# A change to a kernel

A Trainium2 kernel in raw Bass. Each change is traced through the code before it is run; then its result is given, and at the end why.

## The inputs

From the reference program:

~~~python
D_MODEL = 1024
BATCH = 1
SEQ = 512
DEPTH = 2
HEAD_DIM = 64
N_Q_HEADS = 8
N_KV_HEADS = 2
GQA_GROUP = N_Q_HEADS // N_KV_HEADS
WINDOW = 128
ROPE_THETA = 10000.0
RET_HEADS = 4
RET_QK_DIM = 128
RET_V_DIM = 2 * RET_QK_DIM
RET_CHUNK = 128
RET_THETA = 10000.0
D_FF = 4 * D_MODEL
EPS = 1e-6
ATT_Q = N_Q_HEADS * HEAD_DIM
ATT_KV = N_KV_HEADS * HEAD_DIM
RET_QK = RET_HEADS * RET_QK_DIM
RET_V = RET_HEADS * RET_V_DIM
SPLIT_SIZES = (ATT_Q, ATT_KV, ATT_KV, RET_QK, RET_QK, RET_V, RET_V, D_MODEL, D_MODEL)
W_IN = sum(SPLIT_SIZES)
SPLIT_POINTS = tuple(int(v) for v in np.cumsum(SPLIT_SIZES)[:-1])
GRID_W = 64
CTX_LEN = 256
D_MIX = D_MODEL
D_MLSTM = D_MIX // 2
D_NA = D_MIX - D_MLSTM
H_MLSTM = D_MLSTM // HEAD_DIM
H_NA = D_NA // HEAD_DIM
N_GATE = 4 * H_MLSTM
D_IN = 4 * D_MLSTM + 3 * D_NA + N_GATE
MLSTM_CHUNK = 64
NA_ROWS_MAX = 8
NA_COLS = 16
D_FF_2 = 4 * D_MODEL
N_MOD = 6
ROPE_BASE = 10000.0
F_BIAS_LO = 3.0
F_BIAS_HI = 6.0
_drawn_inputs = setup_inputs
def setup_inputs(seed=0):
    out = dict(first_inputs(seed))
    for name, value in second_inputs(seed + 1).items():
        if name != "x":
            out[name + "_2"] = value
    return out
def setup_inputs(seed=0):
    import zlib
    import numpy as np
    out = dict(_drawn_inputs(seed))
    spreads = {}
    factors = {'sinks': 6.938,
     'norm1_g_2': 5.777,
     'mlstm_norm_g_2': 8.0,
     'rpb_2': 8.0,
     'norm2_g_2': 4.381,
     'final_g_2': 2.844}
    for name, (base, spread) in spreads.items():
        noise = np.random.default_rng([zlib.crc32(name.encode()), seed]).standard_normal(out[name].shape)
        drawn = base * np.exp(spread * noise) if base else spread * noise
        out[name] = jnp.asarray(drawn.astype(out[name].dtype))
    for name, factor in factors.items():
        out[name] = (out[name] * factor).astype(out[name].dtype)
    return out
~~~

## The kernel

This version passes the check below. Parts that the changes do not touch are left out, as marked.

~~~python
P = 128
D_MODEL, SEQ, DEPTH = 1024, 512, 2
KT = D_MODEL // P
HALF_KT = KT // 2
TT = SEQ // P
D_FF = 4 * D_MODEL
QUARTERS = D_FF // D_MODEL
EPS = 1e-6
HEAD = 64
WINDOW = 128
ATT_HEADS, ATT_GROUPS = 8, 2
ATT_Q, ATT_KV = 512, 128
RET_HEADS, RET_QK, RET_V = 4, 128, 256
CTX = 256
ALL = CTX + SEQ
ST = ALL // P
# ... lines 17 to 27 left out
BLOCK_FF, HALF_BLOCKS = 4, D_FF // 512 - 2
# ... lines 29 to 42 left out
def weight_stream(inp):
    import numpy as np
    def block(w, rows, cols):
        return w[np.asarray(rows)][:, np.asarray(cols)].reshape(-1, P, len(cols)).transpose(1, 0, 2)
# ... lines 47 to 61 left out
    def mlp_by_sevens(up, down):
        tile(up, 0)
        for b in range(HALF_BLOCKS):
            for t in range(1, BLOCK_FF + 1):
                tile(up, (b * BLOCK_FF + t) * P)
            rows = [np.concatenate([np.arange(t * P, (t + 1) * P) for t in (b * BLOCK_FF + e, b * BLOCK_FF + e + 2)]) for e in range(2)]
            for m in range(0, KT, 2):
                put(*[block(down, rows[e], np.arange(t * P, (t + 1) * P)) for t in (m, m + 1) for e in range(2)])
# ... lines 70 to 75 left out
    at = np.cumsum([0, ATT_Q, ATT_KV, ATT_KV, RET_HEADS * RET_QK, RET_HEADS * RET_QK,
                    RET_HEADS * RET_V, RET_HEADS * RET_V, D_MODEL])
    for l in range(DEPTH):
# ... lines 79 to 90 left out
        rows = np.concatenate(pair)
        for t in range(0, 8, 2):
            put(*[block(inp["w_a"][l], rows, np.arange(m * P, (m + 1) * P)) for m in (t, t + 1)])
# ... lines 94 to 105 left out
        first = {"q": 0, "k": 512, "v": 1024, "o": 1536, "nq": 2048, "nk": 2560, "nv": 3072}
# ... lines 107 to 149 left out
def hybrid_then_dit(nc, dram, out):
# ... lines 151 to 153 left out
    F, R = mybir.dt.float32, mybir.dt.float32r
# ... lines 155 to 158 left out
    def sb(name, at, shape, dt=F):
# ... lines 160 to 179 left out
    SMALL = VECS + 4 * N_VEC + 24
    gain_mix = sb("gain_mix", SMALL, [KT])
    sink_now = sb("sink_now", SMALL + 32, [2, ATT_HEADS])
# ... lines 183 to 186 left out
    tiny = sb("tiny", SMALL + 1088, [2, 16])
# ... lines 188 to 199 left out
    U = DYN + 32 * KB
    aq = sb("aq", U, [4, SEQ])
    ak = sb("ak", U + 8 * KB, [SEQ])
    av = sb("av", U + 10 * KB, [TT, ATT_KV])
    pt_sb = sb("pt_sb", U + 12 * KB, [2, 2, 2, P])
    s_sb = sb("s_sb", 16 * KB, [2, 2, 2 * WINDOW])
    p_sb = sb("p_sb", U + 32 * KB, [2, 2, 2 * WINDOW])
    o_hi = sb("o_hi", U + 16 * KB, [4, SEQ], R)
    o_lo = sb("o_lo", U + 24 * KB, [4, SEQ], R)
# ... lines 209 to 302 left out
    x_spill = nc.dram_tensor("x_spill", [P, KT, SEQ], F, kind="Internal").ap()
    cx_spill = nc.dram_tensor("cx_spill", [P, KT, CTX], F, kind="Internal").ap()
    m_spill = nc.dram_tensor("m_spill", [2, H2, ALL], F, kind="Internal").ap()
    wq_spill = nc.dram_tensor("wq_spill", [2, H2, ALL], F, kind="Internal").ap()
    RET_COL = [0, 512, 896, 1152, 1280]
    ctx = ExitStack()
    with ctx:
        ps = ctx.enter_context(nc.psum_tensor("ps", [P, 8, SEQ], F))
# ... lines 311 to 318 left out
        hi_ready, lo_ready, chunk_used = sem("hi_ready"), sem("lo_ready"), sem("chunk_used")
# ... lines 320 to 331 left out
        sc_ready, s_done, mx_done, nm_ready = sem("sc_ready"), sem("s_done"), sem("mx_done"), sem("nm_ready")
        exp_done, den_done, p_ready, pt_ready = sem("exp_done"), sem("den_done"), sem("p_ready"), sem("pt_ready")
        pt_copied, pv_ready, ohi_ready, olo_ready = sem("pt_copied"), sem("pv_ready"), sem("ohi_ready"), sem("olo_ready")
# ... lines 335 to 337 left out
        tanh_ready, sl_ready, rr_ready, rhi_ready, rlo_ready = sem("tanh_ready"), sem("sl_ready"), sem("rr_ready"), sem("rhi_ready"), sem("rlo_ready")
        t12_ready, mx_ready, mhi_ready, mlo_ready = sem("t12_ready"), sem("mx_ready"), sem("mhi_ready"), sem("mlo_ready")
        v2_ready, uhi_ready, ulo_ready = sem("v2_ready"), sem("uhi_ready"), sem("ulo_ready")
        ct_ready, cs_ready, ada_sum, ada_used = sem("ct_ready"), sem("cs_ready"), sem("ada_sum"), sem("ada_used")
# ... lines 342 to 348 stand in the diff
        sq_c_added, sq_c_used, both_a, both_v, diag_c_ready, rb_c_ready = \
            sem("sq_c_added"), sem("sq_c_used"), sem("both_a"), sem("both_v"), sem("diag_c_ready"), sem("rb_c_ready")
        sq_2_added, sum_by_set, rb_f_ready = sem("sq_2_added"), sem("sum_by_set"), sem("rb_f_ready")
        part_sums, parts_hi, parts_free = sem("part_sums"), sem("parts_hi"), sem("parts_free")
# ... lines 353 to 374 left out
        X, C = slice(CTX, ALL), slice(0, CTX)
# ... lines 376 to 468 left out
        def _(sp):
# ... lines 470 to 486 left out
            for h in range(2):
                half = slice(h * CTX, (h + 1) * CTX)
                for k in range(KT):
                    sp.wait_ge(xf_done, (h + 1) * KT + (k + 1))
                    sp.dma_start(out[:, k, half], x[:, k, half]).then_inc(stored, 16)
            sp.wait_ge(stored, 2 * KT * 16)
        @block.gpsimd
        def _(pool):
            def lower(g, j):
                pool.wait_ge(hi_ready, g * RING + (j + 1))
                for a in range(0, KT * P, LOWER):
                    c = slice(a, a + LOWER)
                    last = nc.gpsimd.tensor_tensor(w_lo[:, j, c], w_raw[:, j % RAW, c], w_hi[:, j, c].bitcast(F), ALU.subtract)
                last.then_inc(lo_ready, 1)
            def mlstm(L, first, g0):
                heads = (ST - first) * 2
# ... lines 503 to 521 left out
                def level(hp, part):
                    c = cols[:, (1, 2)[part], (0, heads)[part]:(heads, 2 * heads)[part]]
                    one = hs[:, hp % 2, first:ST, :, :].rearrange("p t e d -> p (t e) d")
                    pool.wait_ge(ln_v, (L * PAIRS + hp) * 4 + (2, 4)[part])
                    nc.gpsimd.tensor_tensor(one, one, c.rearrange("p (t o) -> p t o", o=1).broadcast_to([P, heads, HEAD]),
# ... lines 527 to 558 left out
            def lower_parts(g, j, pair):
                pool.wait_ge(parts_hi, pair + 1)
                for a in range(0, 3 * QUAD, LOWER):
                    c = slice(a, a + LOWER)
                    last = nc.gpsimd.tensor_tensor(s_lo[j][:, c], s_raw[:, c], s_hi[j][:, c].bitcast(F), ALU.subtract)
# ... lines 564 to 598 left out
        def _(pe):
# ... lines 600 to 610 left out
            def first_chunk(g, j, n):
# ... lines 612 to 618 left out
                last.then_inc(chunk_used, 1)
            def half(j, e):
                for k in range(e * KT // 2, (e + 1) * KT // 2):
                    w = slice(k * P, (k + 1) * P)
                    nc.tensor.matmul(ps[:, j, :], w_hi[:, j, w], h_hi[:, k, :], start=(k == 0), stop=False)
                    nc.tensor.matmul(ps[:, j, :], w_hi[:, j, w], h_lo[:, k, :], start=False, stop=False)
                    last = nc.tensor.matmul(ps[:, j, :], w_lo[:, j, w], h_hi[:, k, :], start=False, stop=(k == KT - 1))
                return last
            def chunk(g, j, rhs_hi, rhs_lo, pads=0):
                arrive(g, j, pads)
                product(g, j, ps[:, j, :], rhs_hi, rhs_lo).then_inc(chunk_used, 1 + pads)
# ... lines 630 to 654 left out
            with pe.Fori(0, DEPTH) as l:
# ... lines 656 to 664 left out
                chunk(g0 + G_KV, 1, h_hi, h_lo, pads=2)
                transposed(g0 + G_KV, 1)
                arrive(g0 + G_RET, 0)
                half(0, 0)
# ... lines 669 to 692 stand in the diff
                        return
                    pe.wait_ge(rz_ready, l * N_ATT + (c + 1))
                    for t in range(TT):
                        last = nc.tensor.transpose(ps[:, c % RING, t * P:(t + 1) * P], stage[:, c % 2, t * P:(t + 1) * P], ident)
                    last.then_inc(rturn_ready, 1)
                pe.wait_ge(c1_loaded, 16)
                pe.wait_ge(rb_copied, 2 * l + 1)
                scores(0)
                scores(1)
# ... lines 702 to 708 stand in the diff
                        half(j, 0)
                    if u >= 1:
                        finish(u - 1)
                    pe.wait_ge(p_ready, l * N_ATT + (u + 1))
# ... lines 713 to 722 left out
                    if c < N_ATT:
                        half(j, 1).then_inc(chunk_used, 1)
# ... lines 725 to 741 left out
                def ret_inner(h):
# ... lines 743 to 745 left out
                    elif h == 1:
                        pe.wait_ge(olo_ready, l * N_ATT + N_ATT)
# ... lines 748 to 773 left out
                half(0, 0)
                ret_squares(RET_HEADS - 1)
                half(0, 1).then_inc(chunk_used, 1)
# ... lines 777 to 786 left out
                for j in range(RING):
                    arrive(g0 + G_WA, j)
                    product(g0 + G_WA, j, ps[:, j, :], o_hi, o_lo, range(0, 4))
                    pe.wait_ge(sl_ready, l * KT + 2 * j + 2)
                    product(g0 + G_WA, j, ps[:, 4 + j, :], o_hi, o_lo, range(4, 8)).then_inc(chunk_used, 1)
# ... lines 792 to 796 left out
                with pe.Fori(0, 2) as i:
                    for j in range(RING):
# ... lines 799 to 806 left out
                        last.then_inc(chunk_used, 1)
# ... lines 808 to 815 left out
                def down(q):
                    with pe.Fori(0, 2) as i:
                        for j in range(RING):
# ... lines 819 to 825 left out
                            last.then_inc(chunk_used, 1)
# ... lines 827 to 903 left out
            def normed(g, j, need_ctx):
# ... lines 905 to 907 left out
                last.then_inc(chunk_used, 1)
            def first_normed(g, need_ctx, n):
# ... lines 910 to 915 left out
                for k in range(KT):
                    pe.wait_ge(hlo_ready, tiles_at(n, second) + k + 1)
                    for j in range(RING - 1):
                        last = block_2(ps[:, j, :] if need_ctx else ps[:, j, CTX:SEQ], j, k, c_hi[:, k, :], c_lo[:, k, :], second)
                        if k == KT - 1:
                            last.then_inc(chunk_used, 1)
                normed(g, RING - 1, need_ctx)
            def hidden_chunk(g, j, done, need_ctx):
# ... lines 924 to 927 left out
                last.then_inc(chunk_used, 1)
# ... lines 929 to 941 left out
            def down_by_sevens(L, b, g, need_ctx):
# ... lines 943 to 964 left out
                def fourth(m):
                    pe.wait_ge(seventh_read, sevenths(L, b, m, 7))
                    seventh(SEVEN_BANKS[m][0], down_at(g, m)[1], True, 3, 6, wide, False).then_inc(chunk_used, 1)
# ... lines 968 to 1026 left out
            def hidden_last(g, L, n, need_ctx):
# ... lines 1028 to 1038 left out
                for j in range(RING - 2, RING):
# ... lines 1040 to 1047 left out
                    last.then_inc(chunk_used, 1)
# ... lines 1049 to 1054 left out
            def attention(L, need_ctx, first, g0):
                def blocks(p):
                    return 2 * KT if has_ctx(p, need_ctx) and (L, p) != (1, 2) else KT
                def parts(p, a):
# ... lines 1059 to 1069 left out
                    if a + 4 == end:
                        last.then_inc(chunk_used, 1)
# ... lines 1072 to 1101 left out
                for k in range(KT):
                    pe.wait_ge(hlo_ready, tiles_at(FIRST_MOD + 2 * L, X) + k + 1)
                    for p in range(2):
                        last = one_block(p, k)
                        if k == KT - 1:
                            last.then_inc(chunk_used, 1)
# ... lines 1108 to 1148 left out
            def neighborhood(L, need_ctx, g0, parts, finish):
# ... lines 1150 to 1153 left out
                def scores(u):
# ... lines 1155 to 1165 left out
                    if t == 0:
                        keys = [kn[r, hp, X].rearrange("p (s k) -> p s k", k=P)[:, 0:TT:TT - 1, :] for r in halves]
                    else:
                        keys = [kn[r, hp, at - P:at + P] for r in halves]
# ... lines 1170 to 1185 left out
                def weighted(u):
# ... lines 1187 to 1190 left out
                    if u and t == 0:
                        pe.wait_ge(olo_ready, DEPTH * N_ATT + L * H2 + group(u, units, need_ctx))
                    local = [] if c else [CT, CT + TT - 1] if t == 0 else [CT + t - 1, CT + t]
                    tiles = local + list(range(CT))
                    for s, tile in enumerate(tiles):
                        for e in range(2):
                            rows = slice(e * HEAD, (e + 1) * HEAD)
                            if c:
                                bank = ps[rows, 7, t * P:(t + 1) * P]
                            elif t == 0:
                                bank = edge_queries(ps[rows, 7, :])
                            else:
                                bank = ps[rows, 7, t * P - P // 2:t * P + P // 2]
# ... lines 1204 to 1206 left out
                def out_block(c, k, part, bank=None):
# ... lines 1208 to 1211 left out
                    else:
                        pe.wait_ge(olo_ready, DEPTH * N_ATT + L * H2 + (k - 3) * (2 if need_ctx else 1))
# ... lines 1214 to 1238 left out
                for i, u in enumerate(rest):
                    if u + 1 < len(units):
                        scores(u + 1)
                    if i:
                        share = early[(i - 1) * len(early) // (len(rest) - 1):i * len(early) // (len(rest) - 1)]
                        for c, k, part in share:
# ... lines 1245 to 1249 left out
                            if (c, k, part) == early[0]:
                                last.then_inc(chunk_used, 3)
# ... lines 1252 to 1261 left out
                if L == 0:
                    pe.wait_ge(olo_ready, DEPTH * N_ATT + H2)
                    pe.wait_ge(both_v, 4)
                    nc.tensor.matmul(ps[:, 7, :], ones, diag_f[:, :, :].rearrange("p t q -> p (t q)"), start=True, stop=True).then_inc(rb_f_ready, 1)
                for c in range(2):
                    for part in both:
                        last = out_block(c, KT - 1, part)
                    last.then_inc(chunk_used, 1)
                for c in range(2, KT - 2):
# ... lines 1271 to 1280 left out
                    last.then_inc(chunk_used, 1)
# ... lines 1282 to 1288 left out
                for c in range(KT - 2, KT):
# ... lines 1290 to 1298 left out
                    last.then_inc(chunk_used, 1)
# ... lines 1300 to 1312 left out
            def mlstm_scores(L, v, first, roped):
# ... lines 1314 to 1323 left out
                for i in range(n):
                    at = slice((t0 + i) * P, (t0 + i + 1) * P)
                    for e in range(2):
                        rows = slice(e * HEAD, (e + 1) * HEAD)
                        last = nc.tensor.matmul(ps[:, 3 + e, i * P:(i + 1) * P], km[rows, hp, at], qm[rows, hp, at], start=True, stop=True)
                last.then_inc(ms_ready, 1)
            def mlstm_additions(L, hp):
# ... lines 1331 to 1334 left out
                for t in range(ST):
                    at = t % 3 * 2 * (HEAD + 1)
                    for e in range(2):
                        rows = slice(e * HEAD, (e + 1) * HEAD)
                        last = nc.tensor.matmul(ps[rows, (3 if hp else 5) + t // 3, at:at + 2 * (HEAD + 1)], k_tok[:, t, rows],
                                                wv[:, t, e, :, :], start=True, stop=True)
                last.then_inc(ds_ready, 1)
            def mlstm_results(L, v, first):
# ... lines 1343 to 1349 left out
                for d in range(2):
                    for i in range(n):
# ... lines 1352 to 1354 left out
                        for e in range(2):
                            rows = slice(e * HEAD, (e + 1) * HEAD)
                            query = qm[rows, hp, t * P:(t + 1) * P] if d else q_w[rows, f, i * P:(i + 1) * P]
                            last = nc.tensor.matmul(ps[:, 5 + e, at:at + HEAD + 1], query, state[rows, t, d, :],
# ... lines 1359 to 1407 left out
        def _(act):
            def split(g, j):
                act.wait_ge(chunk_used, g * RING + (j + 1))
                act.wait_ge(raw_ready[j % RAW], g * 32 + 16 * (RING // RAW + 1 + j // RAW))
                nc.scalar.activation(w_hi[:, j, :], w_raw[:, j % RAW, :], ACT.Copy).then_inc(hi_ready, 1)
# ... lines 1413 to 1418 left out
            def spread_copy(n):
                act.wait_ge(rb_ready, n + 1)
                nc.scalar.activation(rb_now[:, :], ps[:, 5, :], ACT.Copy).then_inc(rb_copied, 1)
# ... lines 1422 to 1424 left out
            def first_split(j):
                act.wait_ge(raw_ready[j % RAW], 16 * (1 + j // RAW))
                nc.scalar.activation(w_hi[:, j, :], w_raw[:, j % RAW, :], ACT.Copy).then_inc(hi_ready, 1)
# ... lines 1428 to 1437 left out
            with act.Fori(0, DEPTH) as l:
                g0 = l * G1
                def to_stage(g, j):
                    act.wait_ge(chunk_used, g * RING + (j + 1))
                    nc.scalar.activation(stage[:, j % 2, :], ps[:, j, :], ACT.Copy).then_inc(bank_read[j], 1)
# ... lines 1443 to 1461 left out
                def probabilities_by_key(u):
                    n = units[u][0]
                    act.wait_ge(pt_ready, l * N_ATT + (u + 1))
                    if u >= 2:
                        act.wait_ge(pv_ready, l * N_ATT + (u - 1))
                    b = slice(0 if n else 1, 2)
                    nc.scalar.activation(pt_sb[:, u % 2, b, :, :],
# ... lines 1469 to 1479 stand in the diff
                    if c >= 2:
                        act.wait_ge(bank_read[(j + 2) % RING], g + (3 if j >= 2 else 2))
                    nc.scalar.activation(stage[:, c % 2, :], ps[:, j, :], ACT.Copy).then_inc(rz_ready, 1)
                    if c == N_ATT - 2:
# ... lines 1484 to 1489 left out
                for u in range(N_ATT):
                    wide = 2 * P if units[u][0] else P
                    act.wait_ge(nm_ready, l * N_ATT + (u + 1))
                    for e in range(2):
                        nc.scalar.activation(p_sb[:, u % 2, e, 0:wide], s_sb[:, u % 2, e, 0:wide], ACT.Exp,
                                             bias=tiny[:, u % 2, e:e + 1], accum_out=tiny[:, u % 2, 4 + e:5 + e])
                    nc.scalar.activation(tiny[:, u % 2, 6:8], tiny[:, u % 2, 2:4], ACT.Exp).then_inc(exp_done, 1)
# ... lines 1497 to 1509 left out
                for h in range(RET_HEADS):
                    act.wait_ge(inner_ready, l * RET_HEADS + (h + 1))
                    b = 4 + 2 * (h % 2)
                    for e in range(2):
                        nc.scalar.activation(r_raw[:, 2 * h + e, :], ps[:, b + e, :], ACT.Copy).then_inc(rcopy_done, 1)
# ... lines 1515 to 1520 left out
                with act.Fori(0, 2) as i:
                    g = g0 + i + G_RG
                    for j in range(RING):
# ... lines 1524 to 1527 left out
                        nc.scalar.activation(r_hi[:, ds(i * 4 + j, 1), :].rearrange("p o t -> p (o t)"), tmp_2[:, j % 2, :], ACT.Copy).then_inc(rhi_ready, 1)
                for j in range(RING):
                    act.wait_ge(chunk_used, (g0 + G_WA) * RING + (j + 1))
                    nc.scalar.activation(y_a[:, 2 * j, :], ps[:, j, :], ACT.Copy)
                    nc.scalar.activation(y_a[:, 2 * j + 1, :], ps[:, 4 + j, :], ACT.Copy).then_inc(bank_read[j], 1)
                    split(g0 + G_WA, j)
                with act.Fori(0, 2) as i:
                    for m in range(RING):
# ... lines 1536 to 1543 left out
                        nc.scalar.activation(mix_hi[:, ds(i * 4 + m, 1), :].rearrange("p o t -> p (o t)"), tmp_2[:, m % 2, :], ACT.Copy).then_inc(mhi_ready, 1)
# ... lines 1545 to 1566 left out
                def up_one(q, i, j):
                    g = g0 + q * 4 + i + G_MLP
                    act.wait_ge(chunk_used, g * RING + (j + 1))
# ... lines 1570 to 1572 left out
                    nc.scalar.activation(u_hi[:, ds(i * 4 + j, 1), :].rearrange("p o t -> p (o t)"), tmp[:, j % 2, :], ACT.Copy).then_inc(uhi_ready, 1)
# ... lines 1574 to 1695 left out
            def gate_columns(L):
# ... lines 1697 to 1699 left out
                nc.scalar.activation(key_t[:, :, :, :], key[:, :, :, 0:H2], ACT.Copy)
                nc.scalar.activation(wkey_t[:, :, :, :], weight[:, :, 0:2, 0:H2], ACT.Copy).then_inc(key_copied, 1)
            def attention(L, need_ctx, first, g0):
                heads = (ST - first) * 2
                def take(p, then_split=True):
# ... lines 1705 to 1707 left out
                    act.wait_ge(chunk_used, g * RING + (j + 1))
# ... lines 1709 to 1716 left out
                    if kind in ("q", "k"):
                        if has_ctx(p, need_ctx):
                            nc.scalar.activation((qm if kind == "q" else km)[:, hp, C], c_bank, ACT.Copy)
                        nc.scalar.activation(zm[:, z % 2, X], x_bank, ACT.Copy).then_inc(bank_read[j], 1)
                    elif kind == "v":
                        nc.scalar.activation(zm[:, z % 2, C], c_bank, ACT.Copy)
                        nc.scalar.activation(zm[:, z % 2, X], x_bank, ACT.Copy).then_inc(z_ready, 1)
                    elif kind == "nv":
# ... lines 1725 to 1727 left out
                        nc.scalar.activation(zn[:, C], c_bank, ACT.Copy)
                        nc.scalar.activation(zn[:, X].rearrange("p (c r) -> p c r", r=GRID_ROWS),
                                             x_bank.rearrange("p (r c) -> p c r", c=GRID_W), ACT.Copy).then_inc(z_ready, 1)
# ... lines 1731 to 1734 left out
                    elif kind in ("nq", "nk"):
                        dst = qn if kind == "nq" else kn
                        if has_ctx(p, need_ctx):
                            nc.scalar.activation(dst[:, hp, C], c_bank, ACT.Copy)
                        one, bank = by_column(dst[:, hp, X]), by_row(x_bank)
                        if kind == "nq":
                            nc.scalar.activation(one[:, :, 0:2 * EDGE].rearrange("p r (a c) -> p r a c", a=2),
                                                 bank.rearrange("p r (a c) -> p r a c", c=EDGE)[:, :, 0:GRID_W // EDGE:GRID_W // EDGE - 1, :], ACT.Copy)
                            one, bank = one[:, :, 2 * EDGE:GRID_W], bank[:, :, EDGE:GRID_W - EDGE]
                        nc.scalar.activation(one, bank, ACT.Copy).then_inc(bank_read[j], 1)
# ... lines 1745 to 1761 left out
                def keys_by_token(hp):
# ... lines 1763 to 1765 left out
                    nc.scalar.activation(k_tok[:, :, :].rearrange("p t d -> p (t d)"), ps[:, 3:5, :].rearrange("p b t -> p (b t)")[:, 0:ALL],
                                         ACT.Copy, scale=HEAD ** -0.5).then_inc(ktok_copied, 1)
# ... lines 1768 to 1770 left out
                def deviation(hp):
                    act.wait_ge(ln_v, (L * PAIRS + hp) * 4 + 3)
                    nc.scalar.activation(cols[:, 2, 0:heads], cols[:, 1, heads:2 * heads], ACT.Sqrt, bias=eps[:, 0:1], scale=1.0 / HEAD).then_inc(ln_a, 1)
                def upper(hp):
                    act.wait_ge(yu_ready, L * 4 + (hp + 1))
                    nc.scalar.activation(ym_hi[:, hp, first * P:ALL], qm[:, hp, first * P:ALL], ACT.Copy).then_inc(yhi_ready, 1)
# ... lines 1777 to 1835 left out
                def context_scores(u):
# ... lines 1837 to 1842 left out
                    nc.scalar.activation(sn[:, u % 2, :, NA_KEYS:NA_KEYS + CTX], ps[:, 3:5, NA_KEYS:NA_KEYS + CTX], ACT.Copy,
                                         scale=HEAD ** -0.5).then_inc(nsc_done, 1)
                def by_key(u):
# ... lines 1846 to 1849 left out
                    nc.scalar.activation(pn[:, :, 0:wide], ps[:, 5:7, 0:wide], ACT.Copy).then_inc(pt_copied, 1)
                def output_upper(u):
                    hp, c, t = units[u]
                    act.wait_ge(pv_ready, unit0 + (u + 1))
                    if c:
                        nc.scalar.activation(yn_hi[hp][:, C], ps[:, 7, 0:CTX], ACT.Copy).then_inc(ohi_ready, 1)
                        return
                    nc.scalar.activation(by_row(yn_hi[hp][:, X]), by_column(ps[:, 7, :]), ACT.Copy).then_inc(ohi_ready, 1)
                    if hp + 2 < H2 // 2:
                        load_bias(L, hp + 2)
                for u, (hp, c, t) in enumerate(units):
# ... lines 1861 to 1869 left out
                    act.wait_ge(nm_ready, unit0 + (u + 1))
                    for e in range(2):
                        last = nc.scalar.activation(sn[:, u % 2, e, lo:NA_KEYS + CTX], sn[:, u % 2, e, lo:NA_KEYS + CTX], ACT.Exp,
                                                    bias=tiny[:, u % 2, e:e + 1], accum_out=tiny[:, u % 2, 2 + e:3 + e])
# ... lines 1874 to 1892 left out
            for L in range(DEPTH):
# ... lines 1894 to 1907 left out
                def up_2(q):
                    with act.Fori(0, 2) as i:
                        g = g0 + q * 4 + i + G_UP
                        for j in range(RING):
                            act.wait_ge(chunk_used, g * RING + (j + 1))
# ... lines 1913 to 1917 left out
                            nc.scalar.activation(u2_hi[:, ds(i * 4 + j, 1), lo:ALL].rearrange("p o t -> p (o t)"), hf_2[:, j % 2, lo:ALL], ACT.Copy).then_inc(uhi_ready, 1)
                def split_parts(g, j, pair):
                    act.wait_ge(chunk_used, g * RING + (j + 1))
                    act.wait_ge(part_sums, pair * 4 + 4)
                    nc.scalar.activation(s_hi[j][:, :], s_raw[:, :], ACT.Copy).then_inc(parts_hi, 1)
                    nc.scalar.activation(w_hi[:, j, :], w_raw[:, j % RAW, :], ACT.Copy).then_inc(hi_ready, 1)
                def tokens_upper(L, b, e):
                    n, wide = sums_of(L, b, e), wide_half(need_ctx)
                    act.wait_ge(token_sums, n * 4 + 2)
                    nc.scalar.activation(t_hi[:, e, 1:4, 0:wide], hid[:, wide:4 * wide].rearrange("p (q t) -> p q t", q=3), ACT.Copy).then_inc(tokens_hi, 1)
                    act.wait_ge(token_sums, n * 4 + 4)
                    nc.scalar.activation(t_hi[:, e, 5:7, 0:wide], t_sum[:, 1:3, 0:wide], ACT.Copy).then_inc(tokens_hi, 1)
                def tokens_upper_first(L, b, e):
                    n, wide = sums_of(L, b, e), wide_half(need_ctx)
                    act.wait_ge(v2_ready, b * BLOCK_FF + (squares_before(L) + 2 * e + 1))
                    nc.scalar.activation(t_hi[:, e, 0, 0:wide], hid[:, 0:wide], ACT.Copy).then_inc(tokens_hi, 1)
                    act.wait_ge(token_sums, n * 4 + 1)
                    nc.scalar.activation(t_hi[:, e, 4, 0:wide], t_sum[:, 0, 0:wide], ACT.Copy).then_inc(tokens_hi, 1)
                def positive(g, j):
                    at = j % 2 * 2 * wide_half(need_ctx)
                    act.wait_ge(chunk_used, g * RING + (j + 1))
# ... lines 1939 to 1964 left out
                def mlp_by_sevens(L, g):
# ... lines 1966 to 1971 left out
                    for i in range(KT):
# ... lines 1973 to 1979 left out
                        nc.scalar.activation(u2_hi[:, i, lo:ALL], hid[:, i % 2 * two:(i % 2 + 1) * two], ACT.Copy).then_inc(uhi_ready, 1)
# ... lines 1981 to 1995 left out
        def _(dve):
# ... lines 1997 to 2008 left out
            def lower(n, k, gain):
                dve.wait_ge(hhi_ready, n * KT + (k + 1))
                nc.vector.scalar_tensor_tensor(h_lo[:, k, :], x[:, k, :], gain[:, k:k + 1], h_hi[:, k, :].bitcast(F),
                                               ALU.mult, ALU.subtract).then_inc(hlo_ready, 1)
# ... lines 2013 to 2031 left out
            with dve.Fori(0, DEPTH) as l:
                g0 = l * G1
                nc.vector.tensor_copy(sink_now[:, 0, :], vec[:, ds(l * ATT_HEADS + V_SINK, ATT_HEADS)]).then_inc(layer_vec, 1)
                dve.wait_ge(layer_vec, l * 4 + 2)
                nc.vector.tensor_scalar(sink_now[:, 1, :], sink_now[:, 0, :], -1.0, None, ALU.mult).then_inc(layer_vec, 1)
# ... lines 2037 to 2054 left out
                for j in range(RING):
                    rope(j, g0, j, att_cos, att_sin, aq[:, j, :])
                rope(RING, g0 + G_KV, 0, att_cos, att_sin, ak[:, :])
                dve.wait_ge(rb_copied, 2 * l + 1)
                dve.wait_ge(rope_done, l * N_ROPE + N_ROPE)
                nc.vector.tensor_tensor(ak[:, :], ak[:, :], rb_now[:, :], ALU.mult).then_inc(ak_ready, 1)
                def values_by_token():
                    dve.wait_ge(vt_ready, l + 1)
                    nc.vector.tensor_tensor(av[:, :, :], ps[:, 6, :].rearrange("p (t d) -> p t d", t=TT),
                                            inv_now[:, 0, :].rearrange("p (t o) -> p t o", o=1).broadcast_to([P, TT, ATT_KV]), ALU.mult).then_inc(v_done, 1)
                def normalised(u):
                    wide = 2 * P if units[u][0] else P
                    c = tiny[:, u % 2, :]
                    dve.wait_ge(exp_done, l * N_ATT + (u + 1))
                    nc.vector.tensor_tensor(c[:, 8:10], c[:, 4:6], c[:, 6:8], ALU.add).then_inc(den_done, 1)
                    dve.wait_ge(den_done, l * (2 * N_ATT) + (2 * u + 1))
                    nc.vector.reciprocal(c[:, 10:12], c[:, 8:10]).then_inc(den_done, 1)
                    dve.wait_ge(den_done, l * (2 * N_ATT) + (2 * u + 2))
                    for e in range(2):
# ... lines 2074 to 2085 stand in the diff
                        v = i - 2 * RET_HEADS
                        dve.wait_ge(rturn_ready, l * 2 * RET_HEADS + (v + 1))
                        nc.vector.tensor_copy(rv[:, :, v * P:(v + 1) * P], ps[:, j, :].rearrange("p (t d) -> p t d", t=TT)).then_inc(bank_read[j], 1)
                        return
                    dve.wait_ge(rz_ready, l * N_ATT + (i + 1))
                    if i:
                        dve.wait_ge(rrope_done, n)
                    nc.vector.tensor_tensor(tmp[:, j % 2, :], stage[:, j % 2, :], ret_cos, ALU.mult).then_inc(rcos_done, 1)
                    dve.wait_ge(turned[i % 2], ret_turned(l, i))
                    nc.vector.tensor_tensor(tmp_2[:, j % 2, :], zs[:, i % 2, :], ret_sin, ALU.mult).then_inc(bank_read[j], 1)
                    dve.wait_ge(rcos_done, n + 1)
# ... lines 2097 to 2116 stand in the diff
                        normalised(u - 1)
                    if u >= 3:
                        output_lower(u - 3)
                    if u >= 2:
# ... lines 2121 to 2162 left out
                with dve.Fori(0, 2) as i:
                    g = g0 + i + G_RG
                    def ret_lower(j):
                        dve.wait_ge(rhi_ready, l * KT + i * 4 + (j + 1))
                        one = (slice(None), ds(i * 4 + j, 1), slice(None))
                        nc.vector.tensor_tensor(r_lo[one].rearrange("p o t -> p (o t)"), tmp_2[:, j % 2, :],
                                                r_hi[one].rearrange("p o t -> p (o t)").bitcast(F), ALU.subtract).then_inc(rlo_ready, 1)
                    for j in range(RING):
                        dve.wait_ge(chunk_used, g * RING + (j + 1))
# ... lines 2172 to 2186 left out
                with dve.Fori(0, 2) as i:
                    for m in range(RING):
                        (ga, ja), (gb, jb), (gy, jy) = [(g0 + i * 3 + (G_MIX + c // RING), c % RING) for c in range(3 * m, 3 * m + 3)]
                        one = (slice(None), ds(i * 4 + m, 1), slice(None))
                        for g, j, dst in ((ga, ja, stage), (gb, jb, stage_2)):
                            dve.wait_ge(chunk_used, g * RING + (j + 1))
# ... lines 2193 to 2197 left out
                        dve.wait_ge(chunk_used, gy * RING + (jy + 1))
# ... lines 2199 to 2207 left out
                        nc.vector.tensor_tensor(mix_lo[one].rearrange("p o t -> p (o t)"), tmp_2[:, m % 2, :],
                                                mix_hi[one].rearrange("p o t -> p (o t)").bitcast(F), ALU.subtract).then_inc(mlo_ready, 1)
                    dve.wait_ge(mlo_ready, l * KT + i * 4 + RING)
                for k in range(KT):
                    j = k % RING
                    dve.wait_ge(chunk_used, (g0 + G_OUT) * RING + (k + 1))
# ... lines 2214 to 2239 left out
                def up(q, i):
                    g = g0 + q * 4 + i + G_MLP
                    last_quarter = isinstance(q, int)
                    def hidden_lower(j):
                        dve.wait_ge(uhi_ready, l * N_MLP + q * KT + i * 4 + (j + 1))
                        one = (slice(None), ds(i * 4 + j, 1), slice(None))
                        nc.vector.tensor_tensor(u_lo[one].rearrange("p o t -> p (o t)"), tmp[:, j % 2, :],
                                                u_hi[one].rearrange("p o t -> p (o t)").bitcast(F), ALU.subtract).then_inc(ulo_ready, 1)
# ... lines 2248 to 2265 left out
                def add_down(g, j, one):
                    dve.wait_ge(chunk_used, g * RING + (j + 1))
# ... lines 2268 to 2310 left out
            def both_norms(col):
# ... lines 2312 to 2316 left out
                def lower(k):
                    dve.wait_ge(hhi_ready, tiles_at(FIRST_MOD, C) + (k + 1))
                    nc.vector.scalar_tensor_tensor(c_lo[:, k, C], hf_2[:, k % 2, C], mod[:, 1, col + k:col + k + 1],
                                                   c_hi[:, k, C].bitcast(F), ALU.add, ALU.subtract).then_inc(hlo_ready, 1)
# ... lines 2321 to 2350 left out
            def ahead_tail(n, m, need_ctx, L, gain, col, g, at, x_banks, c_banks):
# ... lines 2352 to 2357 left out
                def add_second(k):
                    dve.wait_ge(chunk_used, g * RING + k + 1)
# ... lines 2360 to 2369 left out
                def lower(k):
# ... lines 2371 to 2374 left out
                    nc.vector.scalar_tensor_tensor(c_lo[:, k, first], hf_c[:, k % 2, :], mod[:, v, one:one + 1], c_hi[:, k, first].bitcast(F),
                                                   ALU.add, ALU.subtract).then_inc(hlo_ready, 1)
# ... lines 2377 to 2471 left out
            def gate_sums(L, between, values):
# ... lines 2473 to 2484 left out
                nc.vector.scalar_tensor_tensor(run_m[both, :], gates[f, :], 0.0, cum_f[f, :], ALU.min, ALU.subtract).then_inc(gate_v, 1)
                dve.wait_ge(gate_v, L * 9 + 3)
                scans(cum_f, ALU.mult, ALU.add, lambda rows, n: ones[rows, 0:1].broadcast_to([32, n]), run_m, 4)
                nc.vector.tensor_tensor(key_w[both, :], gates[both, :], cum_f[both, :], ALU.subtract).then_inc(gate_v, 1)
# ... lines 2489 to 2499 left out
                nc.vector.tensor_tensor(gap[fw, :, :], key[fw, :, :], ends(fw, 0, ST, P - 1), ALU.subtract).then_inc(decay_v, 1)
                nc.vector.tensor_tensor(gap[bw, :, :], key[bw, :, :], ends(bw, 0, ST, 0), ALU.subtract).then_inc(decay_v, 1)
                nc.vector.tensor_tensor(gap[fq, 1:ST, :], ends(fw, 0, ST - 1, P - 1), top[fw, 1:ST, :], ALU.subtract).then_inc(decay_v, 1)
                nc.vector.tensor_tensor(gap[bq, 2:ST - 1, :], ends(bw, 3, ST, 0), top[bw, 2:ST - 1, :], ALU.subtract).then_inc(decay_v, 1)
                nc.vector.tensor_tensor(gap[bq, 0:1, :], ends(bw, 1, 2, 0), top[bw, 0:1, :], ALU.subtract).then_inc(decay_v, 1)
# ... lines 2505 to 2507 left out
            def neighborhood(L, need_ctx, first, g0):
                units, base, unit0 = natt_units(need_ctx), L * PAIR_UNITS, L * PAIR_UNITS + DEPTH * N_ATT
                def normalised(u):
                    lo = NA_KEYS if units[u][1] else 0
                    dve.wait_ge(exp_done, unit0 + (u + 1))
                    nc.vector.reciprocal(tiny[:, u % 2, 6:8], tiny[:, u % 2, 2:4]).then_inc(nrec_done, 1)
# ... lines 2514 to 2518 left out
                def lower(u):
                    hp, c, t = units[u]
                    dve.wait_ge(ohi_ready, DEPTH * N_ATT + L * H2 + group(u, units, need_ctx) + 1)
                    if c:
                        nc.vector.tensor_tensor(yn_lo[hp][:, C], ps[:, 7, 0:CTX], yn_hi[hp][:, C].bitcast(F), ALU.subtract).then_inc(olo_ready, 1)
                        return
                    nc.vector.tensor_tensor(by_row(yn_lo[hp][:, X]), by_column(ps[:, 7, :]), by_row(yn_hi[hp][:, X].bitcast(F)),
                                            ALU.subtract).then_inc(olo_ready, 1)
# ... lines 2527 to 2533 left out
                for u, (hp, c, t) in enumerate(units):
# ... lines 2535 to 2550 left out
                    nc.vector.tensor_reduce(tiny[:, u % 2, 4:6], sn[:, u % 2, :, lo:NA_KEYS + CTX], AX.X, ALU.max).then_inc(nmx_done, 1)
                    dve.wait_ge(nmx_done, base + (u + 1))
                    nc.vector.tensor_scalar(tiny[:, u % 2, 0:2], tiny[:, u % 2, 4:6], -1.0, None, ALU.mult).then_inc(nm_ready, 1)
# ... lines 2554 to 2563 left out
            def mlstm(L, first, g0):
                heads = (ST - first) * 2
# ... lines 2566 to 2651 left out
                def lower(hp):
                    c = slice(first * P, ALL)
                    dve.wait_ge(yhi_ready, L * 4 + (hp + 1))
                    nc.vector.tensor_tensor(ym_lo[:, hp, c], qm[:, hp, c], ym_hi[:, hp, c].bitcast(F), ALU.subtract).then_inc(ylo_ready, 1)
# ... lines 2656 to 2692 left out
            def add_to_stream(g, j, k, at, need_ctx):
                dve.wait_ge(chunk_used, g * RING + (j + 1))
# ... lines 2695 to 2922 left out
    for queries, keys in grid_columns():
# ... lines 2924 to 2938 left out
    for queries, keys in grid_columns():
        dc = np.clip(keys - queries[:, None] + NA_COLS - 1, 0, 2 * NA_COLS - 2)[:, :, None]
        out.append(rpb[:, :, dr, dc].reshape(*rpb.shape[:2], P, -1))
    both = np.concatenate(out, axis=3)
# ... lines 2943 to 2980 left out
~~~

## The check

Each version is built for the chip and then run in the instruction-level simulator with its race detector on. The run must end, and the outputs must be finite and agree with the reference within bounds. A version can fail by a data race, a semaphore race, a deadlock, NaN or inf, wrong values, a read of memory that it has not written, or a refusal by the build. The simulator fills memory that was never written with NaN and refuses most reads of bytes that still belong to an earlier tile. The race detector takes semaphore waits and drains, with what follows from them, as order. Queue order serves between TensorE's matmuls and transposes, except in the row-tile case below; on another engine it does not order a compute instruction's write after an earlier compute instruction's read, whatever the distance. It also counts as data races, when nothing orders them, two engines on one PSUM bank and 32-partition quadrant, reads included; two matmuls from different row tiles of one tiling mode into one bank and quadrant; and two Pool instructions in which different Q7 cores both read or both write the same 16 partitions, the cores being counted from each operand's start partition. A wait on an engine's compute instruction covers its earlier compute instructions. Most reads of SBUF or PSUM bytes last written under another tensor's name are refused, padding included.

## Change 1, to the kernel above

~~~diff
--- before.py
+++ after.py
@@ -342,7 +342,7 @@
         N_ROPE, N_ATT, N_MLP = 4 + 1, 16, QUARTERS * KT
         G1 = LAYER_1 // RING
         G_KV, G_RET, G_RV, G_RG, G_WA, G_MIX, G_OUT, G_MLP = 1, 2, 4, 6, 8, 9, 15, 17
-        units = [(n, g, i) for n in range(TT) for g in range(ATT_GROUPS) for i in range(2)]
+        units = [(n, i) for n in range(TT) for i in range(ATT_HEADS // ATT_GROUPS)]
         cx_loaded, c2_loaded, xf_done, spilled, reloaded = sem("cx_loaded"), sem("c2_loaded"), sem("xf_done"), sem("spilled"), sem("reloaded")
         mod_ready, gain_ready = sem("mod_ready"), sem("gain_ready")
         sq_c_ready = sem("sq_c_ready")
@@ -669,24 +669,24 @@
                 pe.wait_ge(rope_done, l * N_ROPE + N_ROPE)
                 pe.wait_ge(ak_ready, l + 1)
                 def scores(u):
-                    n, g, i = units[u]
-                    rows = slice(g * HEAD, (g + 1) * HEAD)
+                    n, i = units[u]
                     keys = slice(max(n - 1, 0) * P, (n + 1) * P)
-                    wide = keys.stop - keys.start
-                    for e in range(2):
-                        last = nc.tensor.matmul(ps[:, 4 + u % 2, e * 2 * P:e * 2 * P + wide], aq[rows, 2 * i + e, n * P:(n + 1) * P],
-                                                ak[rows, keys], start=True, stop=True)
+                    at, wide = u % 2 * 2 * P, keys.stop - keys.start
+                    for g in range(ATT_GROUPS):
+                        rows = slice(g * HEAD, (g + 1) * HEAD)
+                        last = nc.tensor.matmul(ps[:, 4 + g, at:at + wide], aq[rows, i, n * P:(n + 1) * P], ak[rows, keys], start=True, stop=True)
                     last.then_inc(sc_ready, 1)
                 def weighted(u):
-                    n, g, i = units[u]
+                    n = units[u][0]
                     pe.wait_ge(pt_copied, l * N_ATT + (u + 1))
                     if u >= 1:
                         pe.wait_ge(olo_ready, l * N_ATT + u)
                     first = 0 if n else 1
                     for b in range(first, 2):
-                        last = nc.tensor.matmul(ps[g * HEAD:(g + 1) * HEAD, 7, 0:2 * P],
-                                                av[:, n - 1 + b, g * HEAD:(g + 1) * HEAD], pt_sb[:, u % 2, b, :, :],
-                                                start=(b == first), stop=(b == 1))
+                        for g in range(ATT_GROUPS):
+                            rows = slice(g * HEAD, (g + 1) * HEAD)
+                            last = nc.tensor.matmul(ps[rows, 7, 0:P], av[:, n - 1 + b, rows], pt_sb[:, u % 2, b, g, :],
+                                                    start=(b == first), stop=(b == 1))
                     last.then_inc(pv_ready, 1)
                 def finish(c):
                     if c < 2 * RET_HEADS:
@@ -702,7 +702,7 @@
                 half(0, 1).then_inc(chunk_used, 1)
                 pe.wait_ge(v_done, l + 1)
                 for u in range(N_ATT):
-                    n, g, i = units[u]
+                    n = units[u][0]
                     c, j = u + 1, (u + 1) % RING
                     if c < N_ATT:
                         arrive(g0 + (G_RET + c // RING), j)
@@ -1469,11 +1469,9 @@
                                          ps[:, 6, :].rearrange("p (b e q) -> p b e q", b=2, e=2)[:, b, :, :],
                                          ACT.Copy).then_inc(pt_copied, 1)
                 def output_upper(u):
-                    n, g, i = units[u]
-                    rows = slice(g * HEAD, (g + 1) * HEAD)
+                    n, i = units[u]
                     act.wait_ge(pv_ready, l * N_ATT + (u + 1))
-                    nc.scalar.activation(o_hi[rows, 2 * i:2 * i + 2, n * P:(n + 1) * P],
-                                         ps[rows, 7, 0:2 * P].rearrange("p (e q) -> p e q", e=2), ACT.Copy).then_inc(ohi_ready, 1)
+                    nc.scalar.activation(o_hi[:, i, n * P:(n + 1) * P], ps[:, 7, 0:P], ACT.Copy).then_inc(ohi_ready, 1)
                 def take(c):
                     g, j = g0 + (G_RET + c // RING), c % RING
                     act.wait_ge(chunk_used, g * RING + (j + 1))
@@ -2074,12 +2072,10 @@
                         last = nc.vector.tensor_scalar(p_sb[:, u % 2, e, 0:wide], p_sb[:, u % 2, e, 0:wide], c[:, 10 + e:11 + e], None, ALU.mult)
                     last.then_inc(p_ready, 1)
                 def output_lower(u):
-                    n, g, i = units[u]
-                    rows = slice(g * HEAD, (g + 1) * HEAD)
-                    at = (rows, slice(2 * i, 2 * i + 2), slice(n * P, (n + 1) * P))
+                    n, i = units[u]
+                    at = (slice(0, P), i, slice(n * P, (n + 1) * P))
                     dve.wait_ge(ohi_ready, l * N_ATT + (u + 1))
-                    nc.vector.tensor_tensor(o_lo[at], ps[rows, 7, 0:2 * P].rearrange("p (e q) -> p e q", e=2),
-                                            o_hi[at].bitcast(F), ALU.subtract).then_inc(olo_ready, 1)
+                    nc.vector.tensor_tensor(o_lo[at], ps[:, 7, 0:P], o_hi[at].bitcast(F), ALU.subtract).then_inc(olo_ready, 1)
                 def take(i):
                     g, j, n = g0 + (G_RET + i // RING), i % RING, l * 2 * RET_HEADS + i
                     if i >= 2 * RET_HEADS:
@@ -2097,20 +2093,20 @@
                     dve.wait_ge(bank_read[j], g + 3)
                     nc.vector.tensor_tensor(rqk[:, i, :], tmp[:, j % 2, :], tmp_2[:, j % 2, :], ALU.add).then_inc(rrope_done, 1)
                 for u in range(N_ATT):
-                    n, g, i = units[u]
-                    wide = 2 * P if n else P
-                    c, h = tiny[:, u % 2, :], 4 * g + 2 * i
+                    n, i = units[u]
+                    at, wide = u % 2 * 2 * P, 2 * P if n else P
+                    c, heads = tiny[:, u % 2, :], slice(i, i + 5, 4)
                     dve.wait_ge(sc_ready, l * N_ATT + (u + 1))
                     if u >= 2:
                         dve.wait_ge(exp_done, l * N_ATT + (u - 1))
-                    nc.vector.scalar_tensor_tensor(s_sb[:, u % 2, :, 0:wide], ps[:, 4 + u % 2, :].rearrange("p (e k) -> p e k", e=2)[:, :, 0:wide],
+                    nc.vector.scalar_tensor_tensor(s_sb[:, u % 2, :, 0:wide], ps[:, 4:6, at:at + wide],
                                                    inv_now[:, 1, n:n + 1], att_mask[:, :, 2 * P - wide:2 * P], ALU.mult, ALU.add).then_inc(s_done, 1)
                     dve.wait_ge(s_done, l * N_ATT + (u + 1))
                     nc.vector.tensor_reduce(c[:, 12:14], s_sb[:, u % 2, :, 0:wide], AX.X, ALU.max).then_inc(mx_done, 1)
                     dve.wait_ge(mx_done, l * (2 * N_ATT) + (2 * u + 1))
-                    nc.vector.scalar_tensor_tensor(c[:, 0:2], c[:, 12:14], -1.0, sink_now[:, 1, h:h + 2], ALU.mult, ALU.min).then_inc(mx_done, 1)
+                    nc.vector.scalar_tensor_tensor(c[:, 0:2], c[:, 12:14], -1.0, sink_now[:, 1, heads], ALU.mult, ALU.min).then_inc(mx_done, 1)
                     dve.wait_ge(mx_done, l * (2 * N_ATT) + (2 * u + 2))
-                    nc.vector.tensor_tensor(c[:, 2:4], c[:, 0:2], sink_now[:, 0, h:h + 2], ALU.add).then_inc(nm_ready, 1)
+                    nc.vector.tensor_tensor(c[:, 2:4], c[:, 0:2], sink_now[:, 0, heads], ALU.add).then_inc(nm_ready, 1)
                     if u == 1:
                         values_by_token()
                     if u >= 1:
~~~

### Trace

**Step 1. The hunks in order.**
- Hunk 1: `units` changes from (n, g, i) to (n, i), with n in 0..3 and i in 0..3, so there are still 16.
- Hunk 2, PE `scores`: head group g now selects PSUM bank 4 + g, and unit parity selects columns 0:256 or 256:512. It reads `aq[rows, i, ...]` and increments `sc_ready`.
- Hunk 2, PE `weighted`: both groups write bank 7 columns 0:128, on partitions 0:64 and 64:128. It increments `pv_ready`.
- Hunk 3, PE loop: only the unpacking of `n`.
- Hunk 4, ACT `output_upper`: one copy of `ps[:, 7, 0:P]` to `o_hi[:, i, n block]`, incrementing `ohi_ready`.
- Hunk 5, DVE `output_lower`: the same shape into `o_lo`, incrementing `olo_ready`.
- Hunk 6, DVE loop: reads `ps[:, 4:6, at:at + wide]` and takes sink columns `slice(i, i + 5, 4)`.

**Step 2. Unit count and order.** N_ATT is 16. `TT` = 4 times `ATT_HEADS // ATT_GROUPS` = 4 gives 16, so every threshold based on l * 16 keeps its meaning. n is 0 for u = 0..3, 1 for u = 4..7, and 3 for u = 12..15. Printed users of `units[u][0]` (ACT exp, `probabilities_by_key`, DVE `normalised`) still take n from position 0.

**Step 3. Do heads, sinks and queries still agree?** Before, unit (n, g, i) at e used rows of g, tile 2i + e, and sink 4g + 2i + e. So tile t on row half g is head 4g + t. Now pair position g uses tile i on row half g, and the sinks are i and i + 4. For i = 3 the slice is 3:8:4, giving 3 and 7, inside the 8 columns of `sink_now`. The output goes to `o_hi[:, i, ...]`, with group g on its own 64 partitions, the same place as before. The mapping holds.

**Step 4. Shapes and operand rules.** The score matmul has K = 64, M = 128, and N = 128 for n = 0 or 256 otherwise. Offset 256 plus 256 ends at 512, the bank's last fp32. The DVE score input is [128, 2, wide] from two banks. `s_sb[:, u % 2, :, 0:wide]` and `att_mask[:, :, ...]` have the same shape. There is only one PSUM tensor input. `output_lower` also has one PSUM input and one SBUF input, both starting at partition 0. Nothing here is illegal.

**Step 5. Row tiles in `scores`.** g = 0 reads partitions 0:64 and g = 1 reads 64:128, so these are different row tiles of one mode. They write banks 4 and 5 respectively. Could successive units put different row tiles into one bank? Bank 4 always receives g = 0 and bank 5 always g = 1, so `ps[:, 4 + g, at:at + wide]` keeps each row tile in its own bank.

**Step 6. Accumulation in bank 7.** For u = 4, b = 0 starts g = 0 on quadrants 0-1, then g = 1 on quadrants 2-3. b = 1 then adds to each. The Trainium skill's PSUM page says that a starting matmul clears bits in its bank only over the quadrants it writes, so the second start leaves the first group's bits. For u = 0 only b = 1 runs, with start and stop both true. Both matmuls have K = 128, so row tiles do not arise. The operand `av[:, n - 1 + b, rows]` takes 64 value columns of group g, and `pt_sb[:, u % 2, b, g, :]` is position g. The values are right, provided that the left-out transposes keep pair position, as the ACT view `"p (b e q) -> p b e q"` indicates.

**Step 7. Order on bank 7.** PE waits `olo_ready >= l*16 + u` before unit u. That DVE subtract waited for `ohi_ready`, and ACT's copy waited for `pv_ready`. `last.then_inc(pv_ready, 1)` sits on the final matmul and covers the earlier ones. ACT reads, DVE reads and PE overwrites in that sequence.

**Step 8. Banks 4 and 5 at the start.** Before, scores(0) wrote bank 4 and scores(1) wrote bank 5, so DVE could read bank 4 while PE filled bank 5. Now, with l = 0:
- scores(0): n = 0, i = 0, `at` = 0, wide = 128. It writes bank 4 and bank 5 columns 0:128. `sc_ready` becomes 1.
- scores(1): n = 0, i = 1, `at` = 256. It writes bank 4 and bank 5 columns 256:384. `sc_ready` becomes 2.

The two calls stand next to each other, and `scores` contains no wait. On DVE, unit 0 runs `dve.wait_ge(sc_ready, l * N_ATT + (u + 1))`, which is 1. That value is met by scores(0) alone. DVE then reads `ps[:, 4:6, 0:128]` over all 128 partitions.

Does anything else order this read against scores(1)? The DVE lines between the wait and the read add only `exp_done`, and only for u >= 2. On PE, `ak_ready`, `rope_done`, `c1_loaded` and `rb_copied` all come before scores(0), so none reports the read of unit 0. `s_done` has no wait between the two score calls. Neither side is ordered.

The columns 0:128 and 256:384 are disjoint, but the PSUM page puts the collision at bank and quadrant, disjoint columns included. The check counts the same pair as a race. Both banks and all four quadrants are shared.

**Step 9. Does the same fault occur later in the loop?** The call that issues scores(u + 2) is in left-out lines. PE waits `p_ready >= l*16 + (u + 1)` in trip u. DVE raises it in `normalised(u)`, called in its trip u + 1 after the unit u + 1 score read has been waited on through `s_done`. If scores(u + 2) follows that wait, at u = 6 the reads of units 6 and 7 are both finished before unit 8 is written. The steady trips would then be ordered. At the end no further score pair is issued ahead of an unread unit. The exposed pair is the prologue, repeated at l = 1 with thresholds 17 and 18.

**Step 10. Other reuse.** `s_sb`, `p_sb` and `tiny` keep their u % 2 slots and their `exp_done` waits. `o_hi` and `o_lo` regions are distinct per (i, n), and all are complete at count 16. No wait was removed.

**Step 11. Weighing.** Arithmetic, head mapping, counts and shapes hold. The one fault is scores(1) on PE against DVE's unit 0 read, both on banks 4 and 5, with no semaphore between them. It is present on every schedule, since neither side waits for the other, and it comes in the first layer's attention. The forecast is a data race by PSUM bank conflict.

Verdict before the run: it fails with a data race (chance of passing: 4 in 100).

### Result

The version failed with a data race.

~~~text
PsumBankConflict: PSUM bank conflict (core 0): DVE READ(ps) and the earlier PE WRITE(ps) both use PSUM bank 4, partitions 0-31, and nothing orders them: the earlier instruction is PE instruction #184 and engine DVE is only synchronized with PE instructions through #183.
Prior Instruction I-1234 :  PE Matmult out=[dt.float32@ps_set+2304:[[4096, 128], [1, 128]]] in=[dt.float32@ak_76_set:[[512, 64], [1, 128]], dt.float32@aq_75_set+512:[[2048, 64], [1, 128]]] start_tensor_calc=True stop_tensor_calc=True tile_size=(64, 128) tile_position=(0, 0) 
Current Instruction I-16482 : DVE TensorScalarPtr wait:S[sc_ready]>=R[DVE_tmp_16479] out=[dt.float32@s_sb_79_set:[[1024, 128], [256, 2], [1, 128]]] in=[dt.float32@ps_set+2048:[[4096, 128], [512, 2], [1, 128]], dt.float32@inv_now_116_set+4:[[12, 128], [1, 1]], dt.float32@c1_56_set+128:[[4736, 128], [256, 2], [1, 128]]] op0=AluOpType.mult reverse0=False op1=AluOpType.add reverse1=False apply_transpose=False is_tensor_scalar_addr=False is_scalar_tensor_tensor=True is_tensor_tensor_scan=False negate_second_output=False  update:S[s_done]++1
~~~

## Trying a fix

Step 8 found this fault. PE #184 is scores(1), g = 0: its output at ps+2304, 256 bytes into bank 4, is columns 256:384 at two bytes' count per step-independent offset, whatever the unit of the message. The DVE read from ps+2048 is unit 0, synchronized through #183 by `sc_ready`. A repair must make PE wait for that read, which `s_done` reports.

~~~diff
--- before.py
+++ after.py
@@ -699,4 +699,5 @@
                 pe.wait_ge(rb_copied, 2 * l + 1)
                 scores(0)
+                pe.wait_ge(s_done, l * N_ATT + 1)
                 scores(1)
                 half(0, 1).then_inc(chunk_used, 1)
~~~

PE now writes unit 1 only after the DVE read of unit 0, which needs only `sc_ready` from scores(0), so no cycle of waits appears. DVE waits for each `s_done` before raising the next, so the new wait sees ordered increments. Later pairs likely follow the `p_ready` wait, which already covers the preceding score read. The remaining risk is a left-out use of banks 4 and 5 that relied on the old parity split. Chance of passing: 88 in 100.

The patched version passed the check.

The run confirms that one `s_done` wait before `scores(1)` cures the race; nothing was run on a chip. It gives up the overlap of `scores(1)`, and of the `half(0, 1)` queued behind it, with the unit 0 read. "256 bytes into bank 4" is false: the offset counts fp32 elements, so it is 256 elements, or 1024 bytes, and no count of two bytes enters. "A repair must make PE wait for that read" is too strict: a DVE wait for `sc_ready` at `l * N_ATT + 2` before the unit 0 read would also order the two accesses. That repair was not run. The forecast's `p_ready` order for later pairs guessed at left-out lines; the pass supports it.

## Why change 1 failed

The deciding rule, from the check and the Trainium skill's PSUM page, is that accesses conflict by bank and 32-partition quadrant, so disjoint columns do not help. In the passing kernel `ps[:, 4 + u % 2, ...]` gave unit 1 the other bank, which protected the read of unit 0. A chip would be harmed when the accesses overlap: the page reports `PSUM_COLLISION` and wrong read data. Not run on a chip.

The trace in hindsight. Step 8 decided the case and holds. Step 9 rested on left-out lines for where later `scores` calls are issued, and said so; the patched version adds a wait before `scores(1)` alone and passes, which supports its reading that the later trips are ordered already. Step 6 assumed that the left-out transposes keep pair position; the patched version, which leaves that mapping unchanged, supports it within the check. The failing run did not reach the repeat at l = 1; the patched version's wait is based on `l * N_ATT`, and its pass covers that layer too. The trace named no second fault, and none showed.

To carry over. When a PSUM layout changes from one bank per unit to column halves of shared banks, recheck every pair of units issued before the first is read, the prologue included: disjoint columns of one bank and quadrant still need a wait between the writing and reading engines.
